# Two-layer macaron encoder with windowed attention and multiscale pooling: slot count of the shared activation pool

A Trainium2 kernel in Tile, reviewed for correctness before it was run.

## The reference

~~~python
import jax, jax.numpy as jnp
from jax import lax
import numpy as np
D_MODEL = 1024
BATCH = 1
SEQ = 512
DEPTH = 2
N_HEADS = 8
N_KV_HEADS = 2
HEAD_DIM = 64
GQA_GROUP = N_HEADS // N_KV_HEADS
ATTN_WIDTH = N_HEADS * HEAD_DIM
KV_WIDTH = N_KV_HEADS * HEAD_DIM
WINDOW = 128
BLOCK = 128
ROPE_THETA = 500000.0
ROT_DIM = HEAD_DIM // 4
POOL_SIZES = (2, 4, 8, 16)
POOL_WIDTH = D_MODEL // 2
POOL_GROUP = POOL_WIDTH // len(POOL_SIZES)
N_BRANCHES = 2
IN_WIDTH = ATTN_WIDTH + 2 * KV_WIDTH + POOL_WIDTH + N_BRANCHES * D_MODEL
D_FF = 2816
EPS = 1e-6
kernel_name = "hybrid_swa_pool_macaron_encoder"
def rms_norm(x, g):
    x32 = x.astype(jnp.float32)
    y = x32 * lax.rsqrt(jnp.mean(x32 * x32, axis=-1, keepdims=True) + EPS)
    return (y * g.astype(jnp.float32)).astype(x.dtype)
def swiglu(u, w1, w3, w2):
    return (jax.nn.silu(u @ w1) * (u @ w3)) @ w2
def rope_tables(s):
    inv_freq = 1.0 / (ROPE_THETA ** (jnp.arange(0, ROT_DIM, 2, dtype=jnp.float32) / ROT_DIM))
    ang = jnp.arange(s, dtype=jnp.float32)[:, None] * inv_freq[None, :]
    return jnp.cos(ang), jnp.sin(ang)
def partial_rope(t, cos, sin):
    half = ROT_DIM // 2
    t32 = t.astype(jnp.float32)
    t1 = t32[..., :half]
    t2 = t32[..., half:ROT_DIM]
    c = cos[None, :, None, :]
    s = sin[None, :, None, :]
    rot = jnp.concatenate([t1 * c - t2 * s, t2 * c + t1 * s, t32[..., ROT_DIM:]], axis=-1)
    return rot.astype(t.dtype)
def banded_blocks(t):
    b, s = t.shape[0], t.shape[1]
    nb = s // BLOCK
    tp = jnp.pad(t, ((0, 0), (BLOCK, BLOCK), (0, 0), (0, 0)))
    parts = [tp[:, i * BLOCK:i * BLOCK + s].reshape(b, nb, BLOCK, t.shape[2], t.shape[3]) for i in range(3)]
    return jnp.concatenate(parts, axis=2)
def windowed_gqa(q, k, v, sink):
    b, s = q.shape[0], q.shape[1]
    nb = s // BLOCK
    qb = q.reshape(b, nb, BLOCK, N_KV_HEADS, GQA_GROUP, HEAD_DIM)
    kb = banded_blocks(k)
    vb = banded_blocks(v)
    scores = jnp.einsum('bnqhgd,bnkhd->bhgnqk', qb, kb).astype(jnp.float32) * (HEAD_DIM ** -0.5)
    blk = jnp.arange(nb)[:, None, None]
    qpos = blk * BLOCK + jnp.arange(BLOCK)[None, :, None]
    kpos = blk * BLOCK - BLOCK + jnp.arange(3 * BLOCK)[None, None, :]
    valid = (jnp.abs(qpos - kpos) <= WINDOW) & (kpos >= 0) & (kpos < s)
    scores = jnp.where(valid, scores, -1e30)
    sink_logit = jnp.broadcast_to(
        sink.astype(jnp.float32).reshape(1, N_KV_HEADS, GQA_GROUP, 1, 1, 1), scores.shape[:-1] + (1,))
    probs = jax.nn.softmax(jnp.concatenate([scores, sink_logit], axis=-1), axis=-1)[..., :-1]
    out = jnp.einsum('bhgnqk,bnkhd->bnqhgd', probs.astype(v.dtype), vb)
    return out.reshape(b, s, ATTN_WIDTH)
def multiscale_pool(p, pool_w, pool_scale):
    b, s, _ = p.shape
    p32 = p.astype(jnp.float32)
    cs = jnp.concatenate([jnp.zeros((b, 1, POOL_WIDTH), jnp.float32), jnp.cumsum(p32, axis=1)], axis=1)
    t = jnp.arange(s)
    outs = []
    for gi, w in enumerate(POOL_SIZES):
        sl = slice(gi * POOL_GROUP, (gi + 1) * POOL_GROUP)
        lo = jnp.clip(t - w // 2, 0, s)
        hi = jnp.clip(t + w // 2, 0, s)
        cnt = (hi - lo).astype(jnp.float32)[None, :, None]
        csg = cs[..., sl]
        mean = (jnp.take(csg, hi, axis=1) - jnp.take(csg, lo, axis=1)) / cnt
        outs.append(mean - p32[..., sl])
    pooled = jnp.stack(outs, axis=2).astype(p.dtype)
    mixed = jnp.einsum('bsgc,gcd->bsgd', pooled, pool_w).reshape(b, s, POOL_WIDTH)
    return mixed * pool_scale
def token_mixer(u, w_in, b_gate, attn_sink, pool_w, pool_scale, w_br_attn, w_br_pool, w_out, cos, sin):
    b, s, _ = u.shape
    proj = u @ w_in
    splits = np.cumsum([ATTN_WIDTH, KV_WIDTH, KV_WIDTH, POOL_WIDTH, D_MODEL]).tolist()
    q, k, v, p, ga, gb = jnp.split(proj, splits, axis=-1)
    q = partial_rope(q.reshape(b, s, N_HEADS, HEAD_DIM), cos, sin)
    k = partial_rope(k.reshape(b, s, N_KV_HEADS, HEAD_DIM), cos, sin)
    v = v.reshape(b, s, N_KV_HEADS, HEAD_DIM)
    y_attn = windowed_gqa(q, k, v, attn_sink) @ w_br_attn
    y_pool = multiscale_pool(p, pool_w, pool_scale) @ w_br_pool
    gate_a = jax.nn.sigmoid(ga + b_gate[:D_MODEL])
    gate_b = jax.nn.sigmoid(gb + b_gate[D_MODEL:])
    return (gate_a * y_attn + gate_b * y_pool) @ w_out
def _w(key, shape, fan_in):
    return jax.random.normal(key, shape, jnp.float32) * (fan_in ** -0.5)
def _gain(key, shape):
    return 1.0 + 0.05 * jax.random.normal(key, shape, jnp.float32)
def setup_inputs(seed: int = 0) -> dict:
    key = jax.random.key(seed)
    ks = jax.random.split(key, 22)
    L = DEPTH
    return {
        "x": jax.random.normal(ks[0], (BATCH, SEQ, D_MODEL), jnp.float32),
        "ffn1_norm": _gain(ks[1], (L, D_MODEL)),
        "ffn1_w1": _w(ks[2], (L, D_MODEL, D_FF), D_MODEL),
        "ffn1_w3": _w(ks[3], (L, D_MODEL, D_FF), D_MODEL),
        "ffn1_w2": _w(ks[4], (L, D_FF, D_MODEL), D_FF),
        "mix_norm": _gain(ks[5], (L, D_MODEL)),
        "w_in": _w(ks[6], (L, D_MODEL, IN_WIDTH), D_MODEL),
        "b_gate": 0.02 * jax.random.normal(ks[7], (L, N_BRANCHES * D_MODEL), jnp.float32),
        "attn_sink": 0.5 * jax.random.normal(ks[8], (L, N_HEADS), jnp.float32),
        "pool_w": _w(ks[9], (L, len(POOL_SIZES), POOL_GROUP, POOL_GROUP), POOL_GROUP),
        "pool_scale": _gain(ks[10], (L, POOL_WIDTH)),
        "w_branch_attn": _w(ks[11], (L, ATTN_WIDTH, D_MODEL), ATTN_WIDTH),
        "w_branch_pool": _w(ks[12], (L, POOL_WIDTH, D_MODEL), POOL_WIDTH),
        "w_out": _w(ks[13], (L, D_MODEL, D_MODEL), D_MODEL),
        "ffn2_norm": _gain(ks[14], (L, D_MODEL)),
        "ffn2_w1": _w(ks[15], (L, D_MODEL, D_FF), D_MODEL),
        "ffn2_w3": _w(ks[16], (L, D_MODEL, D_FF), D_MODEL),
        "ffn2_w2": _w(ks[17], (L, D_FF, D_MODEL), D_FF),
        "final_norm": _gain(ks[18], (D_MODEL,)),
    }
def reference(x, ffn1_norm, ffn1_w1, ffn1_w3, ffn1_w2, mix_norm, w_in, b_gate, attn_sink, pool_w,
              pool_scale, w_branch_attn, w_branch_pool, w_out, ffn2_norm, ffn2_w1, ffn2_w3, ffn2_w2,
              final_norm):
    cos, sin = rope_tables(x.shape[1])
    h = x
    for l in range(DEPTH):
        h = h + 0.5 * swiglu(rms_norm(h, ffn1_norm[l]), ffn1_w1[l], ffn1_w3[l], ffn1_w2[l])
        h = h + token_mixer(rms_norm(h, mix_norm[l]), w_in[l], b_gate[l], attn_sink[l], pool_w[l],
                            pool_scale[l], w_branch_attn[l], w_branch_pool[l], w_out[l], cos, sin)
        h = h + 0.5 * swiglu(rms_norm(h, ffn2_norm[l]), ffn2_w1[l], ffn2_w3[l], ffn2_w2[l])
    return rms_norm(h, final_norm)
_drawn_inputs = setup_inputs
def setup_inputs(seed=0):
    import zlib
    import numpy as np
    out = dict(_drawn_inputs(seed))
    spreads = {}
    factors = {'b_gate': 8.0, 'attn_sink': 25.66}
    for name, (base, spread) in spreads.items():
        noise = np.random.default_rng([zlib.crc32(name.encode()), seed]).standard_normal(out[name].shape)
        drawn = base * np.exp(spread * noise) if base else spread * noise
        out[name] = __import__('jax').numpy.asarray(drawn.astype(out[name].dtype))
    for name, factor in factors.items():
        out[name] = (out[name] * factor).astype(out[name].dtype)
    return out
~~~

## The kernel before

This version deadlocked:

~~~text
DeadlockException: Deadlock detected!
Tile big_690_4369 (needed by I-4370, InstActivation from kernel.py::742) is waiting for a slot of tag 'big' of pool 'act' (bufs=22); all of that tag's slots are held by big_446_3132, big_448_3138, big_458_3207, big_460_3214, big_470_3283, big_472_3290, big_482_3359, big_484_3366, big_515_3536, big_516_3539, big_525_3566, big_526_3569, big_542_3699, big_582_3876, big_586_3887, big_613_4017, big_618_4049, big_621_4075, big_638_4143, big_656_4227, big_660_4238, big_688_4357.
Tile bank_713_4439 (needed by I-4440, InstMatmult from kernel.py::697) is waiting for a slot of tag 'bank' of pool 'pp' (bufs=8); all of that tag's slots are held by bank_661_4241, bank_662_4242, bank_689_4366, bank_691_4378, bank_698_4405, bank_699_4406, bank_703_4413, bank_705_4420.
If the tiles on a line above must be live at the same time, raise bufs= for their tag or give some of them another tag.
  line 879, in kernel: with _tile.TileContext(nc) as tc:
~~~

~~~python
from contextlib import ExitStack
import numpy as np
import concourse.bass as bass
import concourse.tile as tile
from concourse import mybir
from concourse._compat import with_exitstack
F32 = mybir.dt.float32
F32R = mybir.dt.float32r
AF = mybir.ActivationFunctionType
ALU = mybir.AluOpType
AX = mybir.AxisListType
PSUM = bass.MemoryType.PSUM
P = 128
D = 1024
S = 512
DEPTH = 2
KD = D // P
NT = S // P
H = 8
HD = 64
KVH = 2
GRP = H // KVH
AW = H * HD
KVW = KVH * HD
PW = D // 2
PG = 4
POOLS = (2, 4, 8, 16)
DFF = 2816
KF = DFF // P
ROT = HD // 4
HALF = ROT // 2
WINDOW = 128
THETA = 500000.0
EPS = 1e-6
PAD = 16
HT = S // 2
ACTS = 22
RAWS = 9
SPLITS = 4
NEG = -1e30
LEAST = -3e38
KC = 4
LEAD = 9
PORTIONS = ((0, 6), (6, 14), (14, 22))
ATT_WAIT = 4
ATT_GB = 4
WARM = 9
_COLS = {}
def _layout():
    _COLS["g1", 0] = (0, KD)
    _COLS["ident"] = (KD, P)
    at = KD + P
    for l in range(DEPTH):
        for name, n in (("g1", KD), ("gm", KD), ("g2", KD), ("bg", 2 * KD), ("ps", PG), ("sk", H)):
            if (name, l) not in _COLS:
                _COLS[name, l] = (at, n)
                at += n
    for name, n in (("cos", NT * HALF), ("sin", NT * HALF), ("ic", PG * 2 * HALF), ("mask", 3 * P)):
        _COLS[name] = (at, n)
        at += n
    return at
NCOLS = _layout()
@with_exitstack
def encoder_kernel(ctx, tc, x, vec, gfin, w1a, w3a, w2a, w_in, pool_w, w_ba, w_bp, w_out, w1b, w3b, w2b, out):
    nc = tc.nc
    cst = ctx.enter_context(tc.tile_pool(name="cst", bufs=1))
    xp = ctx.enter_context(tc.tile_pool(name="xp", bufs=1))
    act = ctx.enter_context(tc.tile_pool(name="act", bufs=ACTS))
    wp = ctx.enter_context(tc.tile_pool(name="wp", bufs=4))
    tp = ctx.enter_context(tc.tile_pool(name="tp", bufs=2))
    sm = ctx.enter_context(tc.tile_pool(name="sm", bufs=4))
    pp = ctx.enter_context(tc.tile_pool(name="pp", bufs=8, space=PSUM))
    counter = [0]
    def uniq(s):
        counter[0] += 1
        return f"{s}_{counter[0]}"
    def bank(shape=(P, 512)):
        return pp.tile(list(shape), F32, tag="bank", name=uniq("bank"))
    def big(dt=F32R):
        return act.tile([P, 1024], dt, tag="big", name=uniq("big"))
    def two(dt=F32R, pool=None):
        t = (pool or big)(dt)
        return t[:, :512], t[:, 512:]
    pending = {}
    def slot(dt=F32, key="any"):
        if key in pending:
            return pending.pop(key)
        a, pending[key] = two(dt)
        return a
    def raw_tile(dt=F32):
        return wp.tile([P, 1024], dt, tag="raw", name=uniq("raw"), bufs=RAWS)
    def tmp(dt=F32, n=512):
        return tp.tile([P, n], dt, tag="tmp", name=uniq("tmp"), bufs=8)
    def f(ap):
        return ap.bitcast(F32)
    vt = cst.tile([P, NCOLS], F32, name="vt")
    first = KD + P
    nc.scalar.dma_start(out=vt[:, :first], in_=vec[:, :first])
    ones = cst.tile([P, P], F32R, name="ones")
    nc.vector.memset(f(ones), 1.0)
    warm = sm.tile([P, 1], F32, tag="warm", name="warm", bufs=1)
    nc.scalar.activation(warm, f(ones)[:, :1], AF.Sigmoid)
    identr = cst.tile([P, P], F32R, name="identr")
    def col(key, i=0, n=1):
        at = _COLS[key][0] + i
        return vt[:, at : at + n]
    ident = col("ident", 0, P)
    blank = tmp(F32R)
    nc.gpsimd.memset(f(blank), 0.0)
    idle = bank()
    for _ in range(WARM):
        nc.tensor.matmul(idle, lhsT=ones, rhs=blank, start=True, stop=True)
    nsk = cst.tile([P, DEPTH * H], F32, name="nsk")
    def tables():
        nc.scalar.dma_start(out=vt[:, first:], in_=vec[:, first:])
        nc.vector.tensor_copy(out=identr, in_=ident)
        for l in range(DEPTH):
            nc.vector.tensor_scalar(nsk[:, l * H : (l + 1) * H], col(("sk", l), 0, H), -1.0, None, ALU.mult)
    uses = []
    events = {}
    held = set()
    state = {"use": 0, "event": -LEAD}
    raws, parts, loaded = {}, {}, set()
    def event(at, fn, *args):
        events.setdefault(max(at, -LEAD), []).append((fn, args))
    def piece(parts_of):
        i = len(uses)
        uses.append(parts_of)
        event(i - 4, do_load, i, parts_of)
        event(i - 2, do_split, i)
    def load(raw, parts_of):
        for lo, hi, shape, src in parts_of:
            k, c = shape
            nc.sync.dma_start(out=raw[lo:hi, : k * c].rearrange("p (k c) -> p k c", k=k), in_=src)
    def do_load(i, parts_of):
        if i not in loaded:
            loaded.add(i)
            raws[i] = raw_tile()
            load(raws[i], parts_of)
    def do_split(i):
        if i in parts:
            return
        raw = raws.pop(i)
        k, c = uses[i][0][2]
        if i in held:
            parts[i] = [split_sb(raw[:, j * c : (j + 1) * c]) for j in range(k)]
            return
        halve(i, raw, k, c)
    def halve(i, raw, k, c):
        n = k * c
        wh = wp.tile([P, 1024], F32R, tag="wh", name=uniq("wh"), bufs=SPLITS)
        wl = wp.tile([P, 1024], F32R, tag="wl", name=uniq("wl"), bufs=SPLITS)
        nc.scalar.activation(wh[:, :n], raw[:, :n], AF.Copy)
        nc.vector.tensor_tensor(out=wl[:, :n], in0=raw[:, :n], in1=f(wh[:, :n]), op=ALU.subtract)
        parts[i] = (
            wh[:, :n].rearrange("p (k c) -> p k c", k=k),
            wl[:, :n].rearrange("p (k c) -> p k c", k=k),
        )
    def upto(i):
        while state["event"] <= i:
            for fn, args in events.pop(state["event"], []):
                fn(*args)
            state["event"] += 1
    def weights():
        i = state["use"]
        upto(i)
        state["use"] += 1
        return parts.pop(i)
    def wsrc(w, k0, kn, c0, cn):
        return [(0, P, (kn, cn), w[k0 * P : (k0 + kn) * P, c0 : c0 + cn].rearrange("(k p) c -> p k c", p=P))]
    def ksteps(k0, k1, step=KC):
        return [(k, min(step, k1 - k)) for k in range(k0, k1, step)]
    def plan_pair(w, c0, k0=0, k1=KD):
        for k, n in ksteps(k0, k1):
            piece(wsrc(w, k, n, c0, 256))
    def plan_seven(w1, w3, c0):
        i = len(uses)
        uses.extend([None] * 7)
        t = {}
        def fetch(name, w, k):
            t[name] = raw_tile()
            load(t[name], wsrc(w, k, KC, c0, 256))
        def combine(out, a, op, b):
            if out not in t:
                t[out] = raw_tile()
            nc.vector.tensor_tensor(out=t[out], in0=t[a], in1=t[b], op=op)
        def ready(j, name):
            halve(i + j, t[name], KC, 256)
        event(i - 8, fetch, "21", w3, 0)
        event(i - 8, fetch, "22", w3, KC)
        event(i - 7, fetch, "11", w1, 0)
        event(i - 6, fetch, "12", w1, KC)
        event(i - 4, combine, "s3", "11", ALU.subtract, "21")
        event(i - 3, combine, "21", "21", ALU.add, "22")
        event(i - 3, ready, 0, "11")
        event(i - 2, combine, "11", "11", ALU.subtract, "21")
        event(i - 1, ready, 1, "12")
        event(i, ready, 2, "11")
        event(i, combine, "12", "12", ALU.add, "11")
        event(i + 1, ready, 3, "21")
        event(i + 2, ready, 4, "s3")
        event(i + 3, ready, 5, "12")
        event(i + 4, ready, 6, "22")
    def plan_ffn(w1, w3, w2, first, last):
        for f0, f1 in PORTIONS:
            for c in range(f0 // 2, f1 // 2):
                if f0:
                    plan_seven(w1, w3, c * 256)
                    continue
                if first and c == 0:
                    for k, n in ksteps(0, KD, 2):
                        piece(wsrc(w1, k, n, 0, 256))
                        piece(wsrc(w3, k, n, 0, 256))
                    continue
                plan_pair(w1, c * 256)
                plan_pair(w3, c * 256)
            if last and f1 == KF:
                for k0, k1 in ((f0, f1 - KC), (f1 - KC, f1)):
                    for e in range(2):
                        for k, n in ksteps(k0, k1, 2):
                            piece(wsrc(w2, k, n, e * 512, 512))
                            if k1 == f1:
                                held.add(len(uses) - 1)
                continue
            for d in range(KD // 2):
                plan_pair(w2, d * 256, f0, f1)
    C_KV, C_P, C_GA, C_GB = AW, AW + 2 * KVW, AW + 2 * KVW + PW, AW + 2 * KVW + PW + D
    for l in range(DEPTH):
        plan_ffn(w1a[l], w3a[l], w2a[l], l == 0, False)
        wi = w_in[l]
        for k, n in ksteps(0, KD, 2):
            piece(wsrc(wi, k, n, 0, 512))
        plan_pair(wi, C_KV)
        for c in range(2):
            plan_pair(wi, C_P + 256 * c)
        for c in range(4):
            plan_pair(wi, C_GA + 256 * c)
            if c == 3:
                piece([(0, P, (PG, P), pool_w[l].rearrange("g c d -> c g d"))])
        for c in range(4):
            if c == 0:
                for e in range(ATT_GB):
                    plan_pair(wi, C_GB + 256 * e)
            if c >= ATT_GB:
                plan_pair(wi, C_GB + 256 * c)
            piece(wsrc(w_bp[l], 0, 4, 256 * c, 256))
            rows = w_ba[l].rearrange("(g r d) c -> g d r c", g=KVH, r=GRP)
            piece([(g * HD, (g + 1) * HD, (GRP, 256), rows[g][:, :, 256 * c : 256 * (c + 1)]) for g in range(KVH)])
        for c in range(4):
            plan_pair(w_out[l], 256 * c)
        plan_ffn(w1b[l], w3b[l], w2b[l], False, l == DEPTH - 1)
    def mm3(ps, lh, ll, rh, rl, start, stop):
        nc.tensor.matmul(ps, lhsT=lh, rhs=rh, start=start, stop=False)
        nc.tensor.matmul(ps, lhsT=lh, rhs=rl, start=False, stop=False)
        nc.tensor.matmul(ps, lhsT=ll, rhs=rh, start=False, stop=stop)
    def pair(us, k0=0, k1=KD, between=None):
        ps = [bank(), bank()]
        for k, n in ksteps(k0, k1):
            wh, wl = weights()
            for j in range(n):
                if between is not None:
                    between()
                uh, ul = us[k + j - k0]
                for t in range(2):
                    c = slice(t * P, (t + 1) * P)
                    first, last = k + j == k0, k + j == k1 - 1
                    mm3(ps[t], wh[:, j, c], wl[:, j, c], uh, ul, first, last)
        return ps
    def turned(ps, half):
        nc.tensor.matmul(ps, lhsT=half, rhs=identr, start=True, stop=True)
    def split_sb(src, hi=None, lo=None):
        if hi is None:
            hi, lo = two()
        nc.scalar.activation(hi, src, AF.Copy)
        nc.vector.tensor_tensor(out=lo, in0=src, in1=f(hi), op=ALU.subtract)
        return hi, lo
    def gained(src, g):
        hi, lo = two()
        nc.scalar.activation(hi, src, AF.Copy, scale=g)
        nc.vector.scalar_tensor_tensor(out=lo, in0=src, scalar=g, in1=f(hi), op0=ALU.mult, op1=ALU.subtract)
        return hi, lo
    class Norm:
        def __init__(self):
            self.acc = None
        def add(self, src, eng=None):
            if self.acc is None:
                self.acc = sm.tile([P, 512], F32, tag="acc", name=uniq("acc"), bufs=1)
                nc.scalar.activation(self.acc, src, AF.Square)
            else:
                sq = tmp()
                nc.scalar.activation(sq, src, AF.Square)
                (eng or nc.vector).tensor_tensor(out=self.acc, in0=self.acc, in1=sq, op=ALU.add)
        def split(self):
            self.h, self.l = tmp(F32R), tmp(F32R)
            split_sb(self.acc, self.h, self.l)
        def root(self, r, total, n):
            v, s, t = tmp()[:, :n], tmp()[:, :n], tmp()[:, :n]
            nc.vector.tensor_scalar(v, total, 1.0 / D, EPS, ALU.mult, ALU.add)
            nc.scalar.activation(s, v, AF.Sqrt)
            nc.vector.reciprocal(out=r, in_=s)
            nc.vector.tensor_tensor(out=t, in0=r, in1=r, op=ALU.mult)
            nc.vector.tensor_tensor(out=t, in0=t, in1=v, op=ALU.mult)
            nc.vector.tensor_scalar(t, t, -0.5, 1.5, ALU.mult, ALU.add)
            nc.vector.tensor_tensor(out=r, in0=r, in1=t, op=ALU.mult)
        def rows(self):
            ps = bank()
            nc.tensor.matmul(ps, lhsT=ones, rhs=self.h, start=True, stop=False)
            nc.tensor.matmul(ps, lhsT=ones, rhs=self.l, start=False, stop=True)
            r = sm.tile([P, 512], F32, tag="rrow", name=uniq("rrow"), bufs=1)
            self.root(r, ps, 512)
            return r
        def cols(self):
            ps = bank()
            for t in range(NT):
                c = slice(t * P, (t + 1) * P)
                nc.tensor.matmul(ps[:, 2 * t : 2 * t + 2], lhsT=self.h[:, c], rhs=ones[:, :2], start=True, stop=False)
                nc.tensor.matmul(ps[:, 2 * t : 2 * t + 2], lhsT=self.l[:, c], rhs=ones[:, :2], start=False, stop=True)
            r = sm.tile([P, NT], F32, tag="rcol", name=uniq("rcol"), bufs=2)
            self.root(r, ps[:, : 2 * NT].rearrange("p (t e) -> p t e", e=2)[:, :, 0], NT)
            return r
    xs = []
    for k in range(KD):
        xs.append(xp.tile([P, 512], F32, name=f"x{k}"))
        nc.sync.dma_start(out=xs[k], in_=x[k * P : (k + 1) * P, :])
        if k % 2 == 0:
            for i in range((2, 2, 3, 3)[k // 2]):
                do_load(i, uses[i])
    def opening():
        us, norm = [], Norm()
        ps = [[bank(), bank()], [bank(), bank()]]
        for k, n in ksteps(0, KD, 2):
            for j in range(n):
                us.append(gained(xs[k + j], col(("g1", 0), k + j)))
                if j == 0:
                    upto(state["use"])
            w = [weights(), weights()]
            for j in range(n):
                norm.add(xs[k + j], nc.gpsimd)
                uh, ul = us[k + j]
                for b in range(2):
                    for t in range(2):
                        c = slice(t * P, (t + 1) * P)
                        mm3(ps[b][t], w[b][0][:, j, c], w[b][1][:, j, c], uh, ul, k + j == 0, k + j == KD - 1)
        return us, norm, ps
    def residual(k, ps, scale, gain):
        if scale == 1.0:
            nc.vector.tensor_tensor(out=xs[k], in0=ps, in1=xs[k], op=ALU.add)
        else:
            nc.vector.scalar_tensor_tensor(out=xs[k], in0=ps, scalar=scale, in1=xs[k], op0=ALU.mult, op1=ALU.add)
        if gain is not None:
            u = gained(xs[k], col(gain, k))
            nx["us"].append(u)
            nx["norm"].add(xs[k])
    nx = {}
    def ffn(us, norm, g, gain, ups=None):
        r = None
        late = []
        def gate(p):
            ta = []
            for t in range(2):
                a = tmp()
                nc.vector.tensor_tensor(out=a, in0=p[t], in1=r, op=ALU.mult)
                s = tmp()
                nc.scalar.activation(s, a, AF.Sigmoid)
                nc.vector.tensor_tensor(out=a, in0=a, in1=s, op=ALU.mult)
                nc.vector.tensor_tensor(out=a, in0=a, in1=r, op=ALU.mult)
                ta.append(a)
            return ta
        def gated(p, ta, gs):
            for t in range(2):
                nc.vector.tensor_tensor(out=ta[t], in0=p[t], in1=ta[t], op=ALU.mult)
                gs.append(split_sb(ta[t]))
        for f0, f1 in PORTIONS:
            last = f1 == KF
            gs = []
            for c in range(f0 // 2, f1 // 2):
                if f0:
                    seven(forms, gs)
                elif c == 0:
                    late = ups or [pair(us), pair(us)]
                elif c == 1:
                    pa = pair(us)
                    norm.split()
                    r = norm.rows()
                    gated(late[1], gate(late[0]), gs)
                    ta = gate(pa)
                    gated(pair(us), ta, gs)
                    forms, steps = factors(g, r)
                else:
                    ta = gate(pair(us, between=steps))
                    gated(pair(us, between=steps), ta, gs)
            if last and gain is None:
                for t in range(NT):
                    natural(t)
                closing(gs, f0, f1)
                return None, None
            if last:
                nx["us"], nx["norm"] = [], Norm()
            for d in range(KD // 2):
                ps = pair(gs, f0, f1, None if f0 else steps)
                if not f0 and d == KD // 2 - 1:
                    steps(True)
                for t in range(2):
                    residual(2 * d + t, ps[t], 0.5, gain if last else None)
        return nx["us"], nx["norm"]
    def factors(g, r):
        b = {}
        forms = {}
        def scaled(k, t):
            n = f"{1 + k // KC}{1 + t}"
            if n not in b:
                b[n] = big()
            c = slice(t * HT, (t + 1) * HT)
            nc.vector.scalar_tensor_tensor(
                out=f(b[n])[:, k % KC * HT : (k % KC + 1) * HT], in0=xs[k][:, c], scalar=col(g, k), in1=r[:, c],
                op0=ALU.mult, op1=ALU.mult,
            )
        def combine(out, x, op, y):
            if out not in b:
                b[out] = big()
            nc.vector.tensor_tensor(out=f(b[out]), in0=f(b[x]), in1=f(b[y]), op=op)
        def ready(n):
            hi, lo = big(), b.pop(n)
            nc.scalar.activation(hi, f(lo), AF.Copy)
            nc.vector.tensor_tensor(out=lo, in0=f(lo), in1=f(hi), op=ALU.subtract)
            forms[n] = [v.rearrange("p (k c) -> p k c", k=KC) for v in (hi, lo)]
        todo = [(scaled, k, t) for k in range(KD) for t in range(2)]
        todo += [
            (combine, "t1", "12", ALU.subtract, "11"),
            (ready, "11"),
            (combine, "t2", "t1", ALU.subtract, "22"),
            (combine, "t4", "21", ALU.add, "t2"),
            (ready, "21"),
            (ready, "t2"),
            (ready, "t1"),
            (combine, "12", "22", ALU.subtract, "12"),
            (ready, "12"),
            (ready, "22"),
            (ready, "t4"),
        ]
        first = len(todo) - 11
        calls = [0]
        def steps(rest=False):
            calls[0] += 1
            n = calls[0] - 1
            for _ in range(len(todo) if rest else 1 if n < 16 or n % 2 else 0):
                if todo:
                    fn, *a = todo.pop(0)
                    fn(*a)
        return forms, steps
    def seven(forms, gs):
        def product(ps, b, start):
            wh, wl = weights()
            bh, bl = forms[b]
            for k in range(KC):
                for t in range(2):
                    c = slice(t * P, (t + 1) * P)
                    o = ps[:, t * HT : (t + 1) * HT]
                    last = k == KC - 1
                    nc.tensor.matmul(
                        o, lhsT=wh[:, k, c], rhs=bh[:, k, :], start=start and k + t == 0, stop=False, skip_group_check=True
                    )
                    nc.tensor.matmul(o, lhsT=wh[:, k, c], rhs=bl[:, k, :], start=False, stop=False, skip_group_check=True)
                    nc.tensor.matmul(o, lhsT=wl[:, k, c], rhs=bh[:, k, :], start=False, stop=last, skip_group_check=True)
        def kept(ps):
            v = tmp()
            nc.scalar.activation(v, ps, AF.Copy)
            return v
        def silu(a):
            s = tmp()
            nc.scalar.activation(s, a, AF.Sigmoid)
            nc.vector.tensor_tensor(out=a, in0=a, in1=s, op=ALU.mult)
        gh, gl = (big().rearrange("p (s h c) -> p s h c", s=2, h=2) for _ in range(2))
        def hidden(h, v):
            src, hi, lo = v.rearrange("p (s c) -> p s c", s=2), gh[:, :, h, :], gl[:, :, h, :]
            nc.scalar.activation(hi, src, AF.Copy)
            nc.vector.tensor_tensor(out=lo, in0=src, in1=f(hi), op=ALU.subtract)
        x, y, z = bank(), bank(), bank()
        product(x, "11", True)
        p1 = kept(x)
        product(z, "21", True)
        a1 = tmp()
        nc.vector.tensor_tensor(out=a1, in0=z, in1=p1, op=ALU.add)
        silu(a1)
        product(x, "t2", False)
        u2 = kept(x)
        product(y, "t1", True)
        p5 = kept(y)
        product(x, "12", False)
        u3 = kept(x)
        b2 = p5
        nc.vector.tensor_tensor(out=b2, in0=u3, in1=p5, op=ALU.add)
        product(y, "22", False)
        a2 = u2
        nc.vector.tensor_tensor(out=a2, in0=y, in1=u2, op=ALU.add)
        silu(a2)
        product(x, "t4", False)
        nc.vector.tensor_tensor(out=a1, in0=x, in1=a1, op=ALU.mult)
        hidden(0, a1)
        nc.vector.tensor_tensor(out=b2, in0=b2, in1=a2, op=ALU.mult)
        hidden(1, b2)
        for s in range(2):
            gs.append(tuple(v[:, s, :, :].rearrange("p h c -> p (h c)") for v in (gh, gl)))
    xn, gf = [], []
    def natural(t):
        halves = []
        for e in range(2):
            ps = bank()
            for k in range(KD // 2):
                nc.tensor.transpose(ps[:, k * P : (k + 1) * P], xs[e * (KD // 2) + k][:, t * P : (t + 1) * P], ident)
            v = slot(key="xn")
            nc.scalar.activation(v, ps, AF.Copy)
            halves.append(v)
        xn.append(halves)
        if t == 0:
            for e in range(2):
                v = slot(key="gf")
                nc.sync.dma_start(out=v, in_=gfin[e * 512 : (e + 1) * 512].partition_broadcast(P))
                gf.append(v)
    def closing(gs, f0, f1):
        ps = [[bank() for _ in range(NT)] for _ in range(2)]
        for e in range(2):
            for k, n in ksteps(f0, f1 - KC, 2):
                wh, wl = weights()
                for j in range(n):
                    gh, gl = gs[k + j - f0]
                    for t in range(NT):
                        c = slice(t * P, (t + 1) * P)
                        mm3(ps[e][t], gh[:, c], gl[:, c], wh[:, j, :], wl[:, j, :], k + j == f0, False)
        tail = []
        for e in range(2):
            tail.append([w for _ in ksteps(f1 - KC, f1, 2) for w in weights()])
        for t in range(NT):
            c = slice(t * P, (t + 1) * P)
            ss = sm.tile([P, 2], F32, tag="ss", name=uniq("ss"))
            for e in range(2):
                for k in range(KC):
                    gh, gl = gs[f1 - KC + k - f0]
                    mm3(ps[e][t], gh[:, c], gl[:, c], *tail[e][k], False, k == KC - 1)
                v = xn[t][e]
                nc.vector.scalar_tensor_tensor(out=v, in0=ps[e][t], scalar=0.5, in1=v, op0=ALU.mult, op1=ALU.add)
                sq = tmp()
                nc.scalar.activation(sq, v, AF.Square, accum_out=ss[:, e : e + 1])
                nc.vector.tensor_tensor(out=v, in0=v, in1=gf[e], op=ALU.mult)
            tot, r = (sm.tile([P, 1], F32, tag=n, name=uniq(n)) for n in ("tot", "rf"))
            nc.vector.tensor_tensor(out=tot, in0=ss[:, 0:1], in1=ss[:, 1:2], op=ALU.add)
            Norm().root(r, tot, 1)
            nc.vector.tensor_scalar(xn[t][0], xn[t][0], r, None, ALU.mult)
            nc.sync.dma_start(out=out[c, :512], in_=xn[t][0])
            nc.scalar.activation(xn[t][1], xn[t][1], AF.Copy, scale=r)
            nc.scalar.dma_start(out=out[c, 512:], in_=xn[t][1])
    def mixer(l, us, norm, gain):
        norm.split()
        pq = [bank() for _ in range(NT)]
        for k, n in ksteps(0, KD, 2):
            wh, wl = weights()
            for j in range(n):
                uh, ul = us[k + j]
                for t in range(NT):
                    c = slice(t * P, (t + 1) * P)
                    first, last = k + j == 0, k + j == KD - 1
                    mm3(pq[t], uh[:, c], ul[:, c], wh[:, j, :], wl[:, j, :], first, last)
        rc = norm.cols()
        qn = []
        for t in range(NT):
            q = slot(key="qn")
            nc.scalar.activation(q, pq[t], AF.Copy, scale=rc[:, t : t + 1])
            qn.append(q)
        def rope(view, n, c, s):
            t1, t2 = view[:, :, :HALF], view[:, :, HALF:ROT]
            m = [sm.tile([P, 8, HALF], F32, tag="rope", name=uniq("rope"), bufs=8)[:, :n, :] for _ in range(4)]
            for o, a, b in ((m[0], t1, c), (m[1], t2, s), (m[2], t2, c), (m[3], t1, s)):
                nc.vector.tensor_tensor(out=o, in0=a, in1=b, op=ALU.mult)
            nc.vector.tensor_tensor(out=t1, in0=m[0], in1=m[1], op=ALU.subtract)
            nc.vector.tensor_tensor(out=t2, in0=m[2], in1=m[3], op=ALU.add)
        qs = [[], []]
        for t in range(NT):
            tabs = [col(n, t * HALF, HALF)[:, None, :].broadcast_to([P, H, HALF]) for n in ("cos", "sin")]
            rope(qn[t].rearrange("p (h d) -> p h d", h=H), H, *tabs)
            for g in range(KVH):
                q = slot(F32R, f"qs{g}")
                v = q.rearrange("p (h e d) -> p h e d", h=GRP, e=2)
                src = qn[t].rearrange("p (h d) -> p h d", h=H)[:, g * GRP : (g + 1) * GRP, :]
                nc.scalar.activation(v[:, :, 0, :], src, AF.Copy)
                nc.vector.tensor_tensor(out=v[:, :, 1, :], in0=src, in1=f(v[:, :, 0, :]), op=ALU.subtract)
                qs[g].append(q)
        pk = [bank() for _ in range(NT)]
        for k, n in ksteps(0, KD):
            wh, wl = weights()
            for j in range(n):
                uh, ul = us[k + j]
                for t in range(NT):
                    c = slice(t * P, (t + 1) * P)
                    first, last = k + j == 0, k + j == KD - 1
                    mm3(pk[t][:, :256], uh[:, c], ul[:, c], wh[:, j, :], wl[:, j, :], first, last)
        kn = tmp()
        vs = two()
        for t in range(NT):
            c = slice(t * P, (t + 1) * P)
            nc.scalar.activation(kn[:, c], pk[t][:, :P], AF.Copy, scale=rc[:, t : t + 1])
            for g in range(KVH):
                src = pk[t][:, P + g * HD : P + (g + 1) * HD]
                hi, lo = (vs[g][:, t * P + e * HD : t * P + (e + 1) * HD] for e in (g, 1 - g))
                nc.scalar.activation(hi, src, AF.Copy, scale=rc[:, t : t + 1])
                nc.vector.scalar_tensor_tensor(
                    out=lo, in0=src, scalar=rc[:, t : t + 1], in1=f(hi), op0=ALU.mult, op1=ALU.subtract
                )
        ks = []
        for t in range(NT):
            kv = kn[:, t * P : (t + 1) * P].rearrange("p (g d) -> p g d", g=KVH)
            tabs = [col(n, t * HALF, HALF)[:, None, :].broadcast_to([P, KVH, HALF]) for n in ("cos", "sin")]
            rope(kv, KVH, *tabs)
            q = slot(F32R, "ks")
            v = q.rearrange("p (g e u d) -> p g e u d", g=KVH, e=2, u=2)
            for u in range(2):
                nc.scalar.activation(v[:, :, 0, u, :], kv, AF.Copy)
            for u in range(2):
                nc.vector.tensor_tensor(out=v[:, :, 1, u, :], in0=kv, in1=f(v[:, :, 0, u, :]), op=ALU.subtract)
            ks.append(q)
        pls, wins = [], []
        def finish(n):
            for _ in range(n):
                g = len(pls)
                w = POOLS[g]
                s, a = wins.pop(0)
                o = tmp()
                nc.vector.scalar_tensor_tensor(
                    out=o, in0=s[:, PAD : PAD + S], scalar=1.0 / w, in1=a[:, PAD : PAD + S], op0=ALU.mult, op1=ALU.subtract
                )
                e = w // 2
                for side, at in ((0, 0), (1, S - e)):
                    ic = col("ic", (g * 2 + side) * HALF, e)
                    z = sm.tile([P, HALF], F32, tag="edge", name=uniq("edge"), bufs=4)[:, :e]
                    nc.vector.tensor_tensor(out=z, in0=s[:, PAD + at : PAD + at + e], in1=ic, op=ALU.mult)
                    nc.vector.tensor_tensor(out=o[:, at : at + e], in0=z, in1=a[:, PAD + at : PAD + at + e], op=ALU.subtract)
                pls.append(split_sb(o))
        for c in range(2):
            ps = pair(us)
            if c == 0:
                r = norm.rows()
            for t in range(2):
                g = 2 * c + t
                w = POOLS[g]
                n = S + 2 * PAD
                a = tmp(n=n)
                nc.gpsimd.memset(a[:, :PAD], 0.0)
                nc.gpsimd.memset(a[:, PAD + S :], 0.0)
                nc.vector.tensor_tensor(out=a[:, PAD : PAD + S], in0=ps[t], in1=r, op=ALU.mult)
                s = a
                lo, hi = 1, n
                b = tmp(n=n)
                nc.gpsimd.tensor_tensor(out=b[:, lo:hi], in0=a[:, lo - 1 : hi - 1], in1=a[:, lo:hi], op=ALU.add)
                s = b
                m = 1
                while 2 * m < w:
                    lo, hi = lo + m, hi - m
                    b = tmp(n=n)
                    nc.gpsimd.tensor_tensor(out=b[:, lo:hi], in0=s[:, lo - m : hi - m], in1=s[:, lo + m : hi + m], op=ALU.add)
                    s, m = b, 2 * m
                wins.append((s, a))
            if c == 0:
                finish(2)
        kt = [[None, None], [None, None]]
        qt = [None] * H
        def turn_k(g, e):
            ps = bank()
            for t in range(NT):
                at = (g * 2 + e) * P
                turned(ps[:, t * P : (t + 1) * P], ks[t][:, at : at + P])
            kt[g][e] = slot(F32R, "kt")
            nc.scalar.activation(kt[g][e], ps, AF.Copy)
        def turn_q(h):
            g, i = divmod(h, GRP)
            ps = bank()
            for t in range(NT):
                turned(ps[:, t * P : (t + 1) * P], qs[g][t][:, i * P : (i + 1) * P])
            qt[h] = slot(F32R, "qt")
            nc.scalar.activation(qt[h], ps, AF.Copy)
        offs = {1: (0, 0), 2: (0, 384), 0: (1, 0), 3: (1, 256)}
        at_h, at_l = [None] * GRP, [None] * GRP
        live = {}
        def block(s, i, at, n):
            part, o = offs[i]
            return s[part][:, o + at : o + at + n]
        def span(i):
            return max(0, i - 1), min(NT, i + 2)
        def scores(h, i):
            g = h // GRP
            if i == 0:
                live[h] = {n: sm.tile([P, NT], F32, tag=n, name=uniq(n)) for n in ("m", "nm", "den", "es")}
                live[h]["s"] = raw_tile(), tmp()
            j0, j1 = span(i)
            n = (j1 - j0) * P
            ps = bank()
            q = qt[h][:, i * P : (i + 1) * P]
            keys = slice(j0 * P, j1 * P)
            nc.tensor.matmul(ps[:, :n], lhsT=q, rhs=kt[g][0][:, keys], start=True, stop=False)
            nc.tensor.matmul(ps[:, :n], lhsT=q, rhs=kt[g][1][:, keys], start=False, stop=True)
            at = 0 if i else P
            live["max"] = nc.vector.tensor_tensor_reduce(
                out=block(live[h]["s"], i, 0, n),
                in0=ps[:, :n],
                in1=col("mask", at, n),
                scale=1.0,
                scalar=LEAST,
                op0=ALU.add,
                op1=ALU.max,
                accum_out=live[h]["m"][:, i : i + 1],
            )
            if i == NT - 1:
                softmax(h)
        def softmax(h):
            m, nm, den, es, s = (live[h][n] for n in ("m", "nm", "den", "es", "s"))
            k = l * H + h
            nc.vector.tensor_scalar(nm, m, -(HD**-0.5), nsk[:, k : k + 1], ALU.mult, ALU.min)
            for i in range(NT):
                j0, j1 = span(i)
                n = (j1 - j0) * P
                v = block(s, i, 0, n)
                nc.scalar.activation(
                    v, v, AF.Exp, bias=nm[:, i : i + 1], scale=HD**-0.5, accum_out=den[:, i : i + 1]
                )
            nc.scalar.activation(es, nm, AF.Exp, bias=col(("sk", l), h))
            nc.vector.tensor_tensor(out=den, in0=den, in1=es, op=ALU.add)
            nc.vector.reciprocal(out=den, in_=den)
            for i in range(NT):
                j0, j1 = span(i)
                v = block(s, i, 0, (j1 - j0) * P)
                nc.vector.tensor_scalar(v, v, den[:, i : i + 1], None, ALU.mult)
            live[h] = {"s": s, "pts": []}
        order = (0, 3, 1, 2)
        def turn(h, z):
            j = order[z]
            s = live[h]["s"]
            i0, i1 = span(j)
            n = (i1 - i0) * P
            ps = bank()
            for i in range(i0, i1):
                at = (j - span(i)[0]) * P
                nc.tensor.transpose(ps[:, (i - i0) * P : (i - i0 + 1) * P], block(s, i, at, P), ident)
            ph, pl = two()
            nc.scalar.activation(ph[:, :n], ps[:, :n], AF.Copy)
            nc.vector.tensor_tensor(out=pl[:, :n], in0=ps[:, :n], in1=f(ph[:, :n]), op=ALU.subtract)
            live[h]["pts"].append((ph, pl))
        def values(h):
            g, i4 = divmod(h, GRP)
            pts = live.pop(h)["pts"]
            po = bank()
            for z, j in enumerate(order):
                i0, i1 = span(j)
                n = (i1 - i0) * P
                q = slice(i0 * P, i1 * P)
                c = slice(j * P, (j + 1) * P)
                ph, pl = pts[z]
                nc.tensor.matmul(po[:, q], lhsT=vs[g][:, c], rhs=ph[:, :n], start=z == 0, stop=False)
                nc.tensor.matmul(po[:, q], lhsT=vs[g][:, c], rhs=pl[:, :n], start=False, stop=z == NT - 1)
            if at_h[i4] is None:
                at_h[i4], at_l[i4] = two(F32R, raw_tile)
            rows, rest = (slice(e * HD, (e + 1) * HD) for e in (g, 1 - g))
            o = tmp()[rows, :]
            nc.scalar.activation(o, po[rest, :], AF.Copy)
            nc.vector.tensor_tensor(out=o, in0=po[rows, :], in1=o, op=ALU.add)
            live["out"] = nc.scalar.activation(at_h[i4][rows, :], o, AF.Copy)
            nc.vector.tensor_tensor(out=at_l[i4][rows, :], in0=o, in1=f(at_h[i4][rows, :]), op=ALU.subtract)
        heads = [g * GRP + i for i in range(GRP) for g in range(KVH)]
        steps = []
        for n in range(H + 2):
            if n == 0:
                steps += [(turn_k, 0, 0), (turn_k, 0, 1), (turn_q, heads[0]), (turn_k, 1, 0), (turn_k, 1, 1)]
            if n < H - 1:
                steps.append((turn_q, heads[n + 1]))
            if n < H:
                steps += [(scores, heads[n], i) for i in range(NT)]
            if 0 <= n - 2 < H:
                steps.append((values, heads[n - 2]))
            if 0 <= n - 1 < H:
                steps += [(turn, heads[n - 1], z) for z in range(NT)]
        total, slots, done = len(steps), (4 + ATT_GB) * KD - ATT_WAIT, [-ATT_WAIT, 0]
        def attend():
            done[0] += 1
            while done[1] * slots < done[0] * total and done[1] < total:
                fn, *a = steps[done[1]]
                fn(*a)
                done[1] += 1
        mix = []
        gates = []
        for c in range(4):
            ps = pair(us, between=attend)
            for t in range(2):
                y = slot(key="y")
                nc.vector.tensor_tensor(out=y, in0=ps[t], in1=r, op=ALU.mult)
                gates.append(y)
            if c in (1, 2):
                with tc.issue_after(live["max"].ins):
                    finish(1)
            if c == 3:
                wh, wl = weights()
                for g in range(PG):
                    ps = bank()
                    mm3(ps, wh[:, g, :], wl[:, g, :], pls[g][0], pls[g][1], True, True)
                    mix.append(gained(ps, col(("ps", l), g)))
        def gate_b(between=None):
            for p in pair(us, between=between):
                a = slot(key="gb")
                nc.vector.tensor_tensor(out=a, in0=p, in1=r, op=ALU.mult)
                gbs.append(a)
        gbs = []
        for _ in range(ATT_GB):
            gate_b(attend)
        zs = []
        for c in range(4):
            if c >= ATT_GB:
                gate_b()
            with tc.issue_after(live["out"].ins):
                for t in range(2):
                    k = 2 * c + t
                    nc.scalar.activation(gbs[k], gbs[k], AF.Sigmoid, bias=col(("bg", l), KD + k))
                    nc.scalar.activation(gates[k], gates[k], AF.Sigmoid, bias=col(("bg", l), k))
            yp = pair(mix, 0, 4)
            for t in range(2):
                nc.vector.tensor_tensor(out=gbs[2 * c + t], in0=yp[t], in1=gbs[2 * c + t], op=ALU.mult)
            ya = pair(list(zip(at_h, at_l)), 0, 4)
            for t in range(2):
                a = gates[2 * c + t]
                nc.vector.tensor_tensor(out=a, in0=ya[t], in1=a, op=ALU.mult)
                nc.vector.tensor_tensor(out=a, in0=a, in1=gbs[2 * c + t], op=ALU.add)
                zs.append(split_sb(a))
        nx["us"], nx["norm"] = [], Norm()
        for c in range(4):
            ps = pair(zs)
            for t in range(2):
                residual(2 * c + t, ps[t], 1.0, gain)
        return nx["us"], nx["norm"]
    us, norm, ups = opening()
    tables()
    for l in range(DEPTH):
        us, norm = ffn(us, norm, ("g1", l), ("gm", l), ups)
        ups = None
        us, norm = mixer(l, us, norm, ("g2", l))
        us, norm = ffn(us, norm, ("g2", l), ("g1", l + 1) if l + 1 < DEPTH else None)
_WEIGHTS = [
    "ffn1_w1", "ffn1_w3", "ffn1_w2", "w_in", "pool_w", "w_branch_attn", "w_branch_pool", "w_out", "ffn2_w1", "ffn2_w3", "ffn2_w2",
]
def _tables():
    freq = np.float32(1.0) / (np.float32(THETA) ** (np.arange(0, ROT, 2, dtype=np.float32) / np.float32(ROT)))
    ang = np.arange(S, dtype=np.float32)[:, None] * freq[None, :]
    fold = lambda a: a.reshape(NT, P, HALF).transpose(1, 0, 2).reshape(P, NT * HALF)
    ic = np.ones((PG, 2, HALF), np.float32)
    t = np.arange(S)
    for g, w in enumerate(POOLS):
        cnt = np.clip(t + w // 2, 0, S) - np.clip(t - w // 2, 0, S)
        ic[g, 0, : w // 2] = 1.0 / cnt[: w // 2]
        ic[g, 1, : w // 2] = 1.0 / cnt[S - w // 2 :]
    q = np.arange(P)[:, None]
    k = np.arange(3 * P)[None, :] - P
    mask = np.where(np.abs(q - k) <= WINDOW, 0.0, NEG)
    rows = np.broadcast_to(ic.reshape(1, -1), (P, PG * 2 * HALF))
    return [a.astype(np.float32) for a in (fold(np.cos(ang)), fold(np.sin(ang)), rows, mask)]
def kernel(**inputs):
    import concourse.bacc as _bacc
    import concourse.tile as _tile
    from concourse.bass_utils import run_bass_kernel_spmd as _run
    a = {k: np.ascontiguousarray(v) for k, v in inputs.items()}
    fold = lambda v: v.reshape(-1, P).T
    cols = [fold(a["ffn1_norm"][0]), np.eye(P, dtype=np.float32)]
    for l in range(DEPTH):
        cols += [fold(a["ffn1_norm"][l])] if l else []
        cols += [fold(a[n][l]) for n in ("mix_norm", "ffn2_norm", "b_gate", "pool_scale")]
        cols.append(np.broadcast_to(a["attn_sink"][l][None, :], (P, H)))
    vec = np.ascontiguousarray(np.concatenate(cols + _tables(), axis=1))
    send = {"x": np.ascontiguousarray(a["x"].reshape(S, D).T), "vec": vec, "gfin": a["final_norm"]}
    send.update({n: a[n] for n in _WEIGHTS})
    nc = _bacc.Bacc("TRN2", target_bir_lowering=False, num_devices=1)
    arrays, args = {}, []
    for name, v in send.items():
        arrays[f"in_{name}_dram"] = v
        args.append(nc.dram_tensor(f"in_{name}_dram", v.shape, mybir.dt.from_np(v.dtype), kind="ExternalInput").ap())
    args.append(nc.dram_tensor("out_0_dram", (S, D), F32, kind="ExternalOutput").ap())
    with _tile.TileContext(nc) as tc:
        encoder_kernel(tc, *args)
    r = _run(nc, [arrays], core_ids=[0])
    return r.results[0]["out_0_dram"].reshape(1, S, D)
~~~

## The change

The kernel runs the whole two-layer encoder on one core. It splits float32 operands into high and low float32r parts for three-product matmuls, uses a seven-product scheme for most of each FFN's `w1` and `w3` products, and interleaves the attention steps with the gate projections. Most long-lived activations come from one rotating tag, `big`, of 4 KiB per partition. The previous build stopped because all 22 slots of that tag were held while another was needed. This version raises `ACTS` to 30 so that the normalised inputs, queries, keys, probabilities, pool outputs and gates can be live together in the mixer.

~~~diff
--- before.py
+++ after.py
@@ -33,9 +33,9 @@
 THETA = 500000.0
 EPS = 1e-6
 PAD = 16
 HT = S // 2
-ACTS = 22
+ACTS = 30
 RAWS = 9
 SPLITS = 4
 NEG = -1e30
 LEAST = -3e38
~~~

## The check

The check is the build for the chip, then a run in the instruction-level simulator with its race detector on. The run must end, and the outputs must be finite and agree with the reference within bounds. The ways it can end:

A. it passes
B. a data race: two accesses to the same memory (SBUF, PSUM or DRAM) that nothing orders, a PSUM bank conflict among them
C. a semaphore race: a wait that different increments can meet, or an increment or clear that is not ordered with a wait and can change what the wait sees
D. deadlock or hang: instructions wait on each other for ever, whether the build finds the cycle, the simulator stops, or the run times out
E. NaN or inf turns up in an output or on the way
F. wrong values: finite, but they differ from the reference by more than the check allows
G. a read of memory that was never written or still holds another tile's data, or an access out of bounds
H. the build refuses the kernel: no space, an operand or instruction that the hardware rules do not allow, or a check of the builder such as low-precision accumulation
I. the chip stops the program with an error

## The review, before the run

The only changed line is `ACTS = 30`. It feeds `tc.tile_pool(name="act", bufs=ACTS)`, whose one tag is `act.tile([P, 1024], dt, tag="big", ...)`. No instruction, index or dtype changes, so the two questions are whether the pools still fit and whether 30 slots end the deadlock.

**SBUF space, bytes per partition.** All pools are entered on `ctx` at the top of the kernel and stay open to its end, so their sizes add.
- `cst`: `NCOLS` is 136 + 44 + 52 + 512 = 744 floats, which is 2976. `ones` and `identr` take 512 each and `nsk` takes 64. Total 4064.
- `xp`: eight tiles of `[P, 512]` F32, 16384.
- `act`: 30 × 4096 = 122880. It was 22 × 4096 = 90112.
- `wp`: `raw` 9 × 4096, `wh` 4 × 4096, `wl` 4 × 4096, together 69632.
- `tp`: `tmp` has 8 slots sized to its largest tile. That is `n = S + 2 * PAD` = 544 floats, so 8 × 2176 = 17408.
- `sm`: `acc` 2048, `rrow` 2048, `rope` 8 × 256 = 2048, and about 1100 for the small tags after padding to 32 bytes. Total about 7260.

The sum is about 237,630 bytes, or 232 KiB. The Trainium skill ("SBUF — State Buffer") gives 224 KiB of real memory per partition on trn2, and about 208 KiB usable after the DMA-descriptor scratch. Those are 229,376 and 212,992 bytes. The request exceeds the usable figure by about 24,600 bytes and the physical figure by about 8,250. Small errors in the padding estimate cannot close a gap of that size.

With 22 slots the same sum is about 204,860 bytes, which fits with about 8,130 to spare. That allows one more 4096-byte slot; a second misses by a few dozen bytes. The old value was therefore close to the limit, and nothing else was shrunk to pay for eight more slots. `RAWS = 9`, `SPLITS = 4` and the `bufs=8` of `tmp` are unchanged.

**Deadlock.** The old report shows all 22 `big` slots held during the mixer, with all eight `bank` slots held as well.
- Eight `us` pairs stay live until the last `gate_b`.
- `qs` (4), `vs` (1), `ks` (2), `kt` (2), up to four `qt`, `pls` (4) and then `mix` (4) overlap with them in part.
- `y` (4), `gb` (4) and four `turn` pairs per head in flight also overlap.

Peak demand could be near 30, so it is not proven that 30 is enough. Slots are handed out only when instructions are ordered, and the pools need a layout that fits as well. If the ordering pass ran before the space check and still got stuck, the deadlock would be reported first.

**PSUM.** `bank` has 8 tiles of `[P, 512]` F32. Each is one 2 KiB bank, so all 16 KiB is used exactly and nothing changed. `closing` holds 2 × `NT` = 8 banks, which just fits.

**Ordering and races.** Tile derives the waits from tile accesses, and the kernel writes no semaphore by hand. Extra slots add no unordered access.

**Uninitialised reads.** Window sums read only the ranges `lo:hi` that were written, and the pads of `a` are memset. The paired halves from `slot()` are written before use. `seven` starts each bank with `start and k + t == 0`, and the later columns overwrite where the bits are clear.

**Numerics.** The three-product split, the Newton step in `root` and the softmax shift with the sink are untouched. Nothing suggests a value error if the kernel could be built.

**Least trusted place:** `ACTS = 30` against the per-partition budget. The expected first failure is the builder reporting that pool `act` or a later pool does not fit in SBUF.

Chances: A 2%, B 1%, C 0%, D 7%, E 0%, F 1%, G 1%, H 88%, I 0%.

Forecast: H.

## The result

The version was refused by the build.

~~~text
ValueError: Not enough space for pool "wp" with 68 kb per partition, max_allocated=0 in MemoryType.SB. There was 67.875 kb per partition left
  Pool allocated at kernel.py:69
  line 880, in kernel: encoder_kernel(tc, *args)
~~~

## The repair

A later version passed the same check. Against the failing version:

~~~diff
--- before.py
+++ after.py
@@ -34,7 +34,7 @@
 EPS = 1e-6
 PAD = 16
 HT = S // 2
-ACTS = 30
+ACTS = 23
 RAWS = 9
 SPLITS = 4
 NEG = -1e30
@@ -409,20 +409,20 @@
         def scaled(k, t):
             n = f"{1 + k // KC}{1 + t}"
             if n not in b:
-                b[n] = big()
+                b[n] = big(F32)
             c = slice(t * HT, (t + 1) * HT)
             nc.vector.scalar_tensor_tensor(
-                out=f(b[n])[:, k % KC * HT : (k % KC + 1) * HT], in0=xs[k][:, c], scalar=col(g, k), in1=r[:, c],
+                out=b[n][:, k % KC * HT : (k % KC + 1) * HT], in0=xs[k][:, c], scalar=col(g, k), in1=r[:, c],
                 op0=ALU.mult, op1=ALU.mult,
             )
         def combine(out, x, op, y):
             if out not in b:
-                b[out] = big()
-            nc.vector.tensor_tensor(out=f(b[out]), in0=f(b[x]), in1=f(b[y]), op=op)
+                b[out] = big(F32)
+            nc.vector.tensor_tensor(out=b[out], in0=b[x], in1=b[y], op=op)
         def ready(n):
-            hi, lo = big(), b.pop(n)
-            nc.scalar.activation(hi, f(lo), AF.Copy)
-            nc.vector.tensor_tensor(out=lo, in0=f(lo), in1=f(hi), op=ALU.subtract)
+            src, hi, lo = b.pop(n), big(), big()
+            nc.scalar.activation(hi, src, AF.Copy)
+            nc.vector.tensor_tensor(out=lo, in0=src, in1=f(hi), op=ALU.subtract)
             forms[n] = [v.rearrange("p (k c) -> p k c", k=KC) for v in (hi, lo)]
         todo = [(scaled, k, t) for k in range(KD) for t in range(2)]
         todo += [
@@ -738,7 +738,10 @@
             for i in range(i0, i1):
                 at = (j - span(i)[0]) * P
                 nc.tensor.transpose(ps[:, (i - i0) * P : (i - i0 + 1) * P], block(s, i, at, P), ident)
-            ph, pl = two()
+            if z != 1:
+                live[h]["big"] = big()
+            at = 0 if z != 1 else 512
+            ph, pl = (live[h]["big"][:, at + e * n : at + (e + 1) * n] for e in range(2))
             nc.scalar.activation(ph[:, :n], ps[:, :n], AF.Copy)
             nc.vector.tensor_tensor(out=pl[:, :n], in0=ps[:, :n], in1=f(ph[:, :n]), op=ALU.subtract)
             live[h]["pts"].append((ph, pl))
~~~

## Which parts matter

Each of these was run through the same check:

- the repair without its part at lines 412 to 415 (from `b[n] = big()`) of the failing version: passed the check
- only the part of the repair at lines 37 to 37 (from `ACTS = 30`) of the failing version: deadlocked ("DeadlockException: Deadlock detected! / Tile big_731_4561 (needed by I-4562, InstTensorTensor from kernel.py::791) is waiting for a slot of tag 'big' of pool 'act' (bufs=23); all of that tag's slots are held by big_446_3132, big_448_3138, big_458_3207, big_460_3214, big_470_3283, big_472_3290, big_482_3359, big_484_3366, big_515_3536, big_516_3539, big_525_3566, big_526_3569, big_542_3699, big_613_4017, big_618_4049, big_621_4075, big_656_4227, big_693_4391, big_706_4425, big_723_4514, big_725_4520, big_727_4533, big_729_4546. / Tile bank_755_4622 (neede")
- only the part of the repair at lines 412 to 415 (from `b[n] = big()`) of the failing version: was refused by the build ("AssertionError: matmul: lhsT has dtype dt.float32r and rhs dt.float32; when either input is float32 or float32r both must have the same dtype (the compiler back end fails NEFF generation with NCC_IBIR034 "Mixing of 32-bit and non-32-bit Matmult inputs not supported"); tensor_copy one operand into a tile of the other's dtype /   line 837, in encoder_kernel: us, norm = ffn(us, norm, ("g1", l), ("gm", l), ups) /   line 378, in ffn: seven(forms, gs)")
- the repair without its part at lines 420 to 425 (from `b[out] = big()`) of the failing version: was refused by the build ("AssertionError: matmul: lhsT has dtype dt.float32r and rhs dt.float32; when either input is float32 or float32r both must have the same dtype (the compiler back end fails NEFF generation with NCC_IBIR034 "Mixing of 32-bit and non-32-bit Matmult inputs not supported"); tensor_copy one operand into a tile of the other's dtype /   line 840, in encoder_kernel: us, norm = ffn(us, norm, ("g1", l), ("gm", l), ups) /   line 378, in ffn: seven(forms, gs)")
- the repair without its part at lines 741 to 741 (from `ph, pl = two()`) of the failing version: deadlocked ("DeadlockException: Deadlock detected! / Tile big_738_4568 (needed by I-4569, InstTensorTensor from kernel.py::791) is waiting for a slot of tag 'big' of pool 'act' (bufs=23); all of that tag's slots are held by big_453_3139, big_455_3145, big_465_3214, big_467_3221, big_477_3290, big_479_3297, big_489_3366, big_491_3373, big_522_3543, big_523_3546, big_532_3573, big_533_3576, big_549_3706, big_620_4024, big_625_4056, big_628_4082, big_663_4234, big_700_4398, big_713_4432, big_730_4521, big_732_4527, big_734_4540, big_736_4553. / Tile bank_762_4629 (neede")
- only the part of the repair at lines 420 to 425 (from `b[out] = big()`) of the failing version: was refused by the build, as before

## Why

**The fault.** `ACTS = 30` is the `bufs` of pool `act`. Its one tag is `act.tile([P, 1024], dt, tag="big", ...)`, 4096 bytes per partition for each slot. Every pool is entered on `ctx` and stays open to the end, so the sizes add.

**The arithmetic, in bytes per partition.**
- `cst` 4064, `xp` 16384 and `act` 30 × 4096 = 122880 come to 143328.
- `wp` holds `raw` 9, `wh` 4 and `wl` 4, so 17 × 4096 = 69632. That is the message's 68 kb.
- The tool had 67.875 kb left, which is 69504. `wp` misses by 128 bytes.
- `tp` (17408) and `sm` (about 7264) come after it and also have no room. The whole shortfall is about 24,800 bytes.

The two figures imply a limit near 212832, which is 160 bytes under 208 KiB. The runs do not say whether that is padding in the earlier pools or a slightly smaller limit.

**When the check fires.** The refusal is raised from line 880, the call of `encoder_kernel`. The deadlock was reported from line 879, the `TileContext`. The space check therefore stops the build before scheduling. It is not made on entry to the pool. The run with only lines 412 to 415 changed still had 30 slots, yet it was traced as far as line 837 and failed there on a dtype.

**What removes the refusal.** `ACTS = 23` does. By the same count the total becomes about 208,960, some 3,870 under the implied limit. The run with only this line got past the space check. A 24th slot would miss by about 220 bytes (not run).

**What removes the deadlock behind it.** With only `ACTS = 23` the build deadlocked, with all 23 `big` slots held. The waiter is at kernel.py::791. Counted from line 741, that is the multiply into `y = slot(key="y")` in the gate loop. `uniq` numbers tiles in code order, so every printed holder, up to big_729, stands earlier in the code than the waiter, big_731. The later tile waits for earlier ones whose slots are not released.

The change at line 741 lowers the demand. The old `ph, pl = two()` took a whole 1024-column tile for each `turn`. With `order = (0, 3, 1, 2)`, the first two key blocks span two query blocks, so n = 256 and each pair fills only 512 columns. The repair puts the pair for z = 1 in columns 512 and up of the tile made for z = 0. A head then takes three slots instead of four. The repair without this part deadlocked, so the part is needed. It is a real cut in live storage and does not merely silence a check.

**What no run shows to have a part in it.** The dtype changes in `factors` save no slot, and the new `ready` holds one more tile for a moment. The repair without lines 412 to 415 passed. The repair without lines 420 to 425 was refused on a dtype, because it keeps the `big(F32)` of lines 412 to 415. The old `ready` then passes that F32 tile on as `lo`, and `seven` gives it to a matmul beside an F32R operand. The same mismatch stopped the run of lines 412 to 415 alone.

**Not settled.** No run shows whether 30 slots would have ended the deadlock if they had fitted. `ACTS = 23` with line 741 and the old `factors` was not run. The run of lines 420 to 425 alone reports "refused by the build, as before" without its text. It still had 30 slots, which fits a space refusal.

## On a chip

The fault is real on a chip: the pools ask for about 237,600 bytes per partition. The Trainium skill ("SBUF — State Buffer") gives trn2 224 KiB of physical memory, which is 229,376 bytes, so no placement that keeps every pool apart exists. The build stopped first, and nothing ran on a chip.

## The review in hindsight

The forecast was right, and the deciding step was to add up the pools: "All pools are entered on `ctx` at the top of the kernel and stay open to its end, so their sizes add." Its figure of 69632 for `wp` is exactly the tool's 68 kb. It named "pool `act` or a later pool", and the pool refused was the next one, `wp`.

It also worked out that beside the old 22 slots "one more 4096-byte slot" fits and a second misses. That is the value the repair settled on, 23.

It left open whether the deadlock might be reported before the space check. The old report was already there to read: it came from `with _tile.TileContext(nc) as tc:`, where scheduling is done on exit. That alone did not prove that the space check comes earlier, so the 7% for D was fair.

The limit it used, 212,992, is about 160 bytes above the one the tool's figures imply. The gap was far too large for that to matter.

## What to carry to other kernels

When `bufs` goes up to clear a slot deadlock, multiply the extra slots by the tag's largest tile and add every pool that is open at the same time. Compare the sum with the roughly 208 KiB per partition that trn2 leaves usable. The pool named in the refusal may be a later one that did not change. If only a slot or two fits, look for tiles that are partly empty: here one more slot alone still deadlocked, and sharing a half-used tile was also needed.
